# A change to a kernel

A Trainium2 kernel in Tile for eight cores. Each change is traced through the code before it is run; then its result is given, and at the end why.

## The inputs

From the reference program:

~~~python
D_MODEL = 1024
BATCH = 1
SEQ = 1024
DEPTH = 1
HEAD_DIM = 64
MIX_WIDTH = D_MODEL
A_WIDTH = MIX_WIDTH // 2
B_WIDTH = MIX_WIDTH - A_WIDTH
A_HEADS = A_WIDTH // HEAD_DIM
B_HEADS = B_WIDTH // (2 * HEAD_DIM)
DIL_PATTERNS = ((128, 1), (512, 4), (2048, 16))
BAND_BLOCK = 128
Q_BLOCK = 128
N_EXPERTS = 32
TOP_K = 4
D_FF = D_MODEL
SWIGLU_LIMIT = 7.0
SWIGLU_ALPHA = 1.702
MOE_BLOCK = 128
RMS_EPS = 1e-6
ATTN_SCALE = HEAD_DIM ** -0.5
IN_SIZES = (A_WIDTH, A_WIDTH, A_WIDTH, B_WIDTH, B_WIDTH, B_WIDTH)
IN_WIDTH = sum(IN_SIZES)
IN_SPLITS = tuple(int(v) for v in np.cumsum(IN_SIZES)[:-1])
kernel_name = 'hymba_style_dilated_diffattn_moe_block'
_drawn_inputs = setup_float32
def setup_float32(seed: int = 0) -> dict:
    key = jax.random.key(0)
    ks = jax.random.split(key, 24)
    def nrm(k, shape, scale):
        return jax.random.normal(k, shape, jnp.float32) * scale
    def gain(k, shape):
        return 1.0 + nrm(k, shape, 0.05)
    L = DEPTH
    return {
        'x': nrm(ks[0], (BATCH, SEQ, D_MODEL), 1.0),
        'c': nrm(ks[1], (BATCH, D_MODEL), 1.0),
        'w_ada': nrm(ks[2], (L, D_MODEL, 6 * D_MODEL), 0.5 * D_MODEL ** -0.5),
        'b_ada': nrm(ks[3], (L, 6 * D_MODEL), 0.02),
        'norm1_g': gain(ks[4], (L, D_MODEL)),
        'w_in': nrm(ks[5], (L, D_MODEL, IN_WIDTH), D_MODEL ** -0.5),
        'a_q_norm_g': gain(ks[6], (L, HEAD_DIM)),
        'a_k_norm_g': gain(ks[7], (L, HEAD_DIM)),
        'b_q_norm_g': gain(ks[8], (L, HEAD_DIM)),
        'b_k_norm_g': gain(ks[9], (L, HEAD_DIM)),
        'lambda_q1': nrm(ks[10], (L, HEAD_DIM), 0.1),
        'lambda_k1': nrm(ks[11], (L, HEAD_DIM), 0.1),
        'lambda_q2': nrm(ks[12], (L, HEAD_DIM), 0.1),
        'lambda_k2': nrm(ks[13], (L, HEAD_DIM), 0.1),
        'diff_norm_g': gain(ks[14], (L, 2 * HEAD_DIM)),
        'w_out': nrm(ks[15], (L, MIX_WIDTH, D_MODEL), MIX_WIDTH ** -0.5),
        'norm2_g': gain(ks[16], (L, D_MODEL)),
        'w_router': nrm(ks[17], (L, D_MODEL, N_EXPERTS), D_MODEL ** -0.5),
        'b_router': nrm(ks[18], (L, N_EXPERTS), 0.01),
        'w_gate_up': nrm(ks[19], (L, N_EXPERTS, D_MODEL, 2 * D_FF), D_MODEL ** -0.5),
        'b_gate_up': nrm(ks[20], (L, N_EXPERTS, 2 * D_FF), 0.01),
        'w_down': nrm(ks[21], (L, N_EXPERTS, D_FF, D_MODEL), D_FF ** -0.5),
        'b_down': nrm(ks[22], (L, N_EXPERTS, D_MODEL), 0.01),
    }
def setup_float32(seed=0):
    import zlib
    import numpy as np
    out = dict(_drawn_inputs(seed))
    spreads = {}
    factors = {'norm1_g': 3.248,
     'a_q_norm_g': 8.0,
     'a_k_norm_g': 8.0,
     'b_q_norm_g': 5.846,
     'b_k_norm_g': 5.38,
     'lambda_q1': 200.0,
     'lambda_q2': 72.592,
     'diff_norm_g': 4.256,
     'b_router': 15.411,
     'b_gate_up': 40.199,
     'b_down': 48.97,
     'norm2_g': 3.112,
     'lambda_k2': 8.0}
    for name, (base, spread) in spreads.items():
        noise = np.random.default_rng([zlib.crc32(name.encode()), seed]).standard_normal(out[name].shape)
        drawn = base * np.exp(spread * noise) if base else spread * noise
        out[name] = jnp.asarray(drawn.astype(out[name].dtype))
    for name, factor in factors.items():
        out[name] = (out[name] * factor).astype(out[name].dtype)
    return out
def setup_inputs():
    return {k: jnp.asarray(v).astype(jnp.bfloat16) for k, v in setup_float32(0).items()}
~~~

## The kernel

This version passes the check below. Parts that the changes do not touch are left out, as marked.

~~~python
import numpy as np
from concourse import mybir
import concourse.bass as bass
from concourse.kernels.custom_comms import mesh
G8 = [list(range(8))]
BF = mybir.dt.bfloat16
F16 = mybir.dt.float16
F32 = mybir.dt.float32
I32 = mybir.dt.int32
AF = mybir.ActivationFunctionType
OP = mybir.AluOpType
AX = mybir.AxisListType
ET = mybir.EngineType
NEG = -60000.0
def input_shard_spec():
    ax = ("core_a", "core_b", "hbm")
    return {
        "w_ada": (None, None, ax),
        "b_ada": (None, ax),
        "w_gate_up": (None, ax, None, None),
        "b_gate_up": (None, ax, None),
        "w_down": (None, ax, None, None),
    }
def host_tables():
    i = np.arange(128)
    u = np.arange(1024)
    def lnc(d):
        c = (d >= 0) * ((d <= 128) * 1.0 + ((d % 4 == 0) & (d <= 512)) + (d % 16 == 0))
        return np.where(c > 0, np.log(np.maximum(c, 1)), NEG)
    def caus(d):
        return np.where(d >= 0, 0.0, NEG)
    t = {}
    t["tabA"] = lnc(i[:, None] - (u[None, :] - 896)).astype(np.float16)
    tb = []
    for par in range(2):
        tb.append(caus(par * 128 + i[:, None] - (u[None, :] - 768)))
    t["tabB"] = np.stack(tb).astype(np.float16)
    sl = []
    for r in range(8):
        sa = 2.0 ** -(r + 1)
        sb = 2.0 ** -(2 * (r // 2 + 1))
        sl.append(np.stack([sa * u, sb * u, sb * u])[None])
    t["slrow"] = np.stack(sl).astype(np.float16)
    t["identh"] = np.eye(128).astype(np.float16)
    tri = (i[:, None] < i[None, :]).astype(np.float16)
    t["tri"] = tri
    return t
def kernel(tc, ins, outs):
    nc = tc.nc
    out = outs[0]
    pid = nc.partition_id()
    par = pid % 2
    T = {k: nc.inline_tensor(v, name="ct_" + k) for k, v in host_tables().items()}
    import contextlib
    es = contextlib.ExitStack()
    with es:
        dp = es.enter_context(tc.tile_pool(name="dram", bufs=1, space=bass.MemoryType.DRAM))
        cp = es.enter_context(tc.sbuf_pool(name="const", bufs=1))
        wp = es.enter_context(tc.sbuf_pool(name="wts", bufs=1))
        pools = {}
        def after(a, b):
            tc.add_manual_dep(a.ins, b.ins.name, mybir.DependencyInfo(mybir.DependencyClass.NoSync, mybir.DependencyReason.SCHED_ONLY), reason="issue order")
        phase = contextlib.ExitStack()
        es.enter_context(phase)
        def set_psum(**kw):
            phase.close()
            pools.clear()
            for k, n in kw.items():
                pools[k] = phase.enter_context(tc.tile_pool(name="ps" + k, bufs=n, space=bass.MemoryType.PSUM, reuse_waits="tile"))
        def pA(shape, dt=F32):
            return pools["A"].tile(shape, dt, name="pa", tag="pa")
        def pB(shape, dt=F32):
            return pools["B"].tile(shape, dt, name="pb", tag="pb")
        def pP(shape, dt=F32):
            return pools["P"].tile(shape, dt, name="pp", tag="pp")
        def pS(shape, dt=F32):
            return pools["S"].tile(shape, dt, name="psm", tag="psm")
        def pX(shape, dt=F32):
            return pools["X"].tile(shape, dt, name="px", tag="px")
        set_psum(P=2, X=1, B=1, S=2, T=1, O=1)
        def pT1(shape, dt=F16):
            return pools["T"].tile(shape, dt, name="pt1", tag="pt1")
        def pO(shape, dt=F32):
            return pools["O"].tile(shape, dt, name="po", tag="po")
        mm = nc.tensor.matmul
        V, S, GP = nc.vector, nc.scalar, nc.gpsimd
        hall = dp.tile([1024, 1024], F16, name="hall")
        part = dp.tile([1280, 1024], BF, name="part")
        identh = cp.tile([128, 128], F16, name="identh")
        identb = cp.tile([128, 128], BF, name="identb")
        tri = cp.tile([128, 128], F16, name="tri")
        eps = cp.tile([128, 1], F32, name="eps")
        ones16 = cp.tile([128, 128], F16, name="ones16")
        vrow = cp.tile([128, 128], BF, name="vrow")
        vcol = cp.tile([128, 32], F32, name="vcol")
        vc2 = cp.tile([128, 80], F32, name="vc2")
        gateB = cp.tile([128, 2, 1024], F16, name="gateB")
        x2 = cp.tile([128, 1024], F32, name="x2")
        modc = cp.tile([128, 48], F32, name="modc")
        G2 = cp.tile([128, 8], F32, name="G2")
        V.memset(eps[:], 1e-6)
        V.memset(ones16[:], 1.0)
        vrow2 = cp.tile([128, 128], BF, name="vrow2")
        nc.sync.dma_start(out=identh[:], in_=T["identh"][:, :])
        nc.sync.dma_start(out=vrow[0:8, :], in_=ins["c"][0].rearrange("(a b) -> a b", b=128))
        for nm, r0, n in [("b_ada", 24, 6), ("norm1_g", 8, 8), ("norm2_g", 16, 8)]:
            nc.scalar.dma_start(out=vrow[r0:r0 + n, :], in_=ins[nm][0].rearrange("(a b) -> a b", b=128))
        V.memset(vrow2[:], 0.0)
        nc.gpsimd.dma_start(out=vrow2[0:1, :], in_=ins["diff_norm_g"][0:1, :])
        for k, nm in enumerate(["a_q_norm_g", "a_k_norm_g", "b_q_norm_g", "b_k_norm_g", "lambda_q1", "lambda_k1", "lambda_q2", "lambda_k2"]):
            nc.gpsimd.dma_start(out=vrow2[1 + k:2 + k, 0:64], in_=ins[nm][0:1, :])
        nc.gpsimd.dma_start(out=vrow2[16:80, :], in_=ins["b_gate_up"][0].rearrange("e (a b) -> (e a) b", b=128))
        ap = es.enter_context(contextlib.ExitStack())
        at = ap.enter_context(tc.sbuf_pool(name="att", bufs=1))
        at2 = ap.enter_context(tc.sbuf_pool(name="att2", bufs=2))
        e0 = ap.enter_context(tc.sbuf_pool(name="xw", bufs=1))
        e1s = ap.enter_context(contextlib.ExitStack())
        e1 = e1s.enter_context(tc.sbuf_pool(name="early", bufs=1))
        wada = e1.tile([128, 8, 768], BF, name="wada", tag="r2")
        wsrc = ins["w_ada"][0].rearrange("(k p) n -> p k n", p=128)
        for h in range(2):
            nc.sync.dma_start(out=wada[:, 4 * h:4 * h + 4, :], in_=wsrc[:, 4 * h:4 * h + 4, :])
        wq = []
        def wload(out, in_, lim=3):
            d = nc.sync.dma_start(out=out, in_=in_)
            if len(wq) >= lim:
                tc.add_manual_dep(d.ins, wq[-lim].ins.name, mybir.DependencyInfo(mybir.DependencyClass.Sync, mybir.DependencyReason.DATA), reason="few loads in flight")
            wq.append(d)
            return d
        xw = e0.tile([128, 8, 1024], BF, name="xw", tag="xw")
        xsb = xw
        xsrc = ins["x"][0].rearrange("(t p) d -> p t d", p=128)
        wload(xsb[:, 0:2, :], xsrc[:, 0:2, :])
        wraw = e1.tile([128, 8, 576], BF, name="wraw")
        wi = ins["w_in"][0].rearrange("(k p) n -> p k n", p=128)
        hB = pid // 2
        wload(wraw[:, :, 0:64], wi[:, :, bass.ds(pid * 64, 64)], 2)
        wload(wraw[:, :, 64:128], wi[:, :, bass.ds(pid * 64 + 512, 64)], 2)
        wload(wraw[:, :, 256:320], wi[:, :, bass.ds(pid * 64 + 1024, 64)], 2)
        wload(wraw[:, :, 128:256], wi[:, :, bass.ds(hB * 128 + 2048, 128)], 2)
        wload(wraw[:, :, 320:448], wi[:, :, bass.ds(hB * 128 + 2560, 128)], 2)
        wload(wraw[:, :, 448:576], wi[:, :, bass.ds(hB * 128 + 1536, 128)], 2)
        wload(xsb[:, 2:4, :], xsrc[:, 2:4, :], 2)
        kT = at.tile([128, 3, 1024], F16, name="kT")
        V.memset(kT[64:128, :, :], 0.0)
        wload(out=kT[64:65, :, :], in_=T["slrow"][bass.ds(pid, 1), 0, :, :])
        tabA = at.tile([128, 1024], F16, name="tabA")
        tabB = at.tile([128, 1024], F16, name="tabB")
        wload(out=tabA[:], in_=T["tabA"][:, :])
        wload(out=tabB[:], in_=T["tabB"][bass.ds(par, 1), :, :].rearrange("o p n -> p (o n)"))
        wload(out=tri[:], in_=T["tri"][:, :])
        gu_t, dn_t = {}, {}
        def load_gu(e, pool, tag):
            gu = pool.tile([128, 8, 2048], BF, name="gu", tag=tag)
            gs = ins["w_gate_up"][0, e].rearrange("(k p) n -> p k n", p=128)
            for h in range(8):
                wload(gu[:, h, :], gs[:, h, :])
            gu_t[e] = gu
        def load_dn(e, pool, tag, lim=3):
            dn = pool.tile([128, 8, 1024], BF, name="dn", tag=tag)
            ds_ = ins["w_down"][0, e].rearrange("(k p) n -> p k n", p=128)
            for h in range(4):
                wload(dn[:, 2 * h:2 * h + 2, :], ds_[:, 2 * h:2 * h + 2, :], lim)
            dn_t[e] = dn
        bdn = cp.tile([32, 1024], BF, name="bdn")
        wr = cp.tile([128, 8, 32], BF, name="wr")
        wload(out=wr[:], in_=ins["w_router"][0].rearrange("(k p) n -> p k n", p=128))
        brr = cp.tile([1, 32], BF, name="brr")
        wload(out=brr[:], in_=ins["b_router"][0:1, :])
        wload(out=bdn[:], in_=ins["b_down"][0])
        xmine = cp.tile([128, 1024], BF, name="xmine")
        wload(out=xmine[:], in_=ins["x"][0, bass.ds(pid * 128, 128), :])
        for h in range(2, 4):
            wload(xsb[:, 2 * h:2 * h + 2, :], xsrc[:, 2 * h:2 * h + 2, :])
        load_gu(0, wp, "gu0")
        dn_t[0] = wp.tile([128, 8, 1024], BF, name="dn", tag="dn0")
        gu_t[1] = wp.tile([128, 8, 2048], BF, name="gu", tag="gu1")
        pieces = []
        for h in range(4):
            pieces.append((dn_t[0][:, 2 * h:2 * h + 2, :], ins["w_down"][0, 0].rearrange("(k p) n -> p k n", p=128)[:, 2 * h:2 * h + 2, :]))
        for h in range(8):
            pieces.append((gu_t[1][:, h, :], ins["w_gate_up"][0, 1].rearrange("(k p) n -> p k n", p=128)[:, h, :]))
        wosrc = ins["w_out"][0].rearrange("(k p) n -> p k n", p=128)
        def loads(t):
            wload(xw[:, t, :], wosrc[:, t, :])
            for _ in range(1 + t % 2 if t < 7 else 3):
                if pieces:
                    wload(*pieces.pop(0))
        msch = contextlib.ExitStack()
        V.tensor_copy(identb[:], identh[:])
        qTa = at.tile([128, 1024], F16, name="qTa")
        qTb = at.tile([128, 2, 512], F16, name="qTb")
        vA = at.tile([128, 8, 64], F16, name="vA")
        vB = at.tile([128, 8, 128], F16, name="vB")
# ... lines 195 to 198 left out
        ones32 = at.tile([128, 128], F32, name="ones32")
        GP.memset(ones32[:], 1.0)
        pv = pB([128, 30], BF)
        nc.tensor.transpose(pv[:], vrow[0:30, :], identb[0:30, 0:30])
        V.tensor_copy(vcol[:, 0:30], pv[:])
        sc = at.tile([128, 8], F32, name="sc")
        S.activation(sc[:], vcol[:, 0:8], AF.Exp, scale=-1.0)
        V.tensor_scalar_add(sc[:], sc[:], 1.0)
        V.reciprocal(sc[:], sc[:])
        V.tensor_tensor(out=sc[:], in0=sc[:], in1=vcol[:, 0:8], op=OP.mult)
        c2 = at.tile([128, 8, 2], F16, name="c2")
        V.tensor_copy(c2[:, :, 0], sc[:])
        V.tensor_tensor(out=c2[:, :, 1], in0=sc[:], in1=c2[:, :, 0], op=OP.subtract)
        pm = pB([128, 6, 2])
        for j in range(6):
            for k in range(8):
                mm(pm[:, j, :], lhsT=wada[:, k, j * 128:(j + 1) * 128], rhs=c2[:, k, :], start=(k == 0), stop=(k == 7))
        mloc = at.tile([128, 6], F32, name="mloc")
        V.tensor_reduce(out=mloc[:], in_=pm[:], axis=AX.X, op=OP.add)
        V.tensor_tensor(out=mloc[:], in0=mloc[:], in1=vcol[:, 24:30], op=OP.add)
        mesh.tile_mesh_allgather_device(tc, modc[:].rearrange("p (r f) -> p r f", r=8), mloc[:], "R p f -> S p R f", replica_groups=G8)
        mhalf = cp.tile([128, 8], F32, name="mhalf")
        V.memset(mhalf[:], -0.5)
        ssx = at.tile([128, 8], F32, name="ssx")
        rstd = at.tile([128, 8], F32, name="rstd")
        xT = e1.tile([128, 8, 1024], BF, name="xT")
        xpt = {}
        def xtile(t):
            pt = pX([128, 8, 128], BF)
            for k in range(8):
                nc.tensor.transpose(pt[:, k, :], xsb[:, t, k * 128:(k + 1) * 128], identb[:])
            jk = at2.tile([128, 1024], BF, name="jk", tag="jk", bufs=1)
            S.activation(jk[:], xsb[:, t, :], AF.Square, accum_out=ssx[:, t:t + 1])
            xpt[t] = pt
        def xtile2(t):
            V.tensor_copy(xT[:, :, t * 128:(t + 1) * 128], xpt[t][:])
            GP.tensor_scalar(rstd[:, t:t + 1], ssx[:, t:t + 1], 1.0 / 1024, 1e-6, op0=OP.mult, op1=OP.add)
            GP.tensor_tensor(out=rstd[:, t:t + 1], in0=rstd[:, t:t + 1], in1=mhalf[:, 0:1], op=OP.pow)
            loads(t)
# ... lines 238 to 240 left out
        G1 = at.tile([128, 8], F32, name="G1")
        V.scalar_tensor_tensor(out=G1[:], in0=modc[:, 8:16], scalar=1.0, in1=vcol[:, 8:16], op0=OP.add, op1=OP.mult)
        sh16 = at.tile([128, 16], F16, name="sh16")
        V.tensor_copy(sh16[:, 0:8], modc[:, 0:8])
        ws = e1.tile([128, 8, 576], F16, name="ws", tag="r2")
# ... lines 246 to 250 left out
        bB = e1.tile([128, 576], F32, name="bB")
        def setup1():
            pb1 = pS([128, 448])
            for k in range(8):
                mm(pb1[:], lhsT=sh16[:, k:k + 1].to_broadcast([128, 128]), rhs=wraw[:, k, 0:448], start=(k == 0), stop=(k == 7))
            S.copy(bB[:, 0:448], pb1[:])
            for k in range(8):
                GP.tensor_scalar(ws[:, k, 448:576], wraw[:, k, 448:576], G1[:, k:k + 1], None, op0=OP.mult)
            pb2 = pS([128, 128])
            for k in range(8):
                mm(pb2[:], lhsT=sh16[:, k:k + 1].to_broadcast([128, 128]), rhs=wraw[:, k, 448:576], start=(k == 0), stop=(k == 7))
            S.copy(bB[:, 448:576], pb2[:])
        gq = at.tile([128, 2], F32, name="gq")
        lp = at.tile([128, 2], F32, name="lp")
        le = at.tile([128, 2], F32, name="le")
        nlam = at.tile([128, 1], F32, name="nlam")
        bvA = at.tile([128, 64], F32, name="bvA")
        bvB = at.tile([128, 128], F32, name="bvB")
        mg = at.tile([128, 16], F16, name="mg")
        identf = cp.tile([128, 128], F32, name="identf")
        wrs = at.tile([128, 8, 32], F16, name="wrs")
        rB = at.tile([128, 32], F32, name="rB")
        dg = at.tile([128, 1], F32, name="dg")
# ... lines 274 to 314 left out
        mx = at.tile([128, 16], F32, name="mx")
        lsum = at.tile([128, 16], F32, name="lsum")
        sendA = at.tile([128, 8, 64], F16, name="sendA")
        recvA = at.tile([128, 8, 64], F16, name="recvA")
        sendB = at.tile([128, 8, 128], F16, name="sendB")
        recvB = at.tile([128, 8, 128], F16, name="recvB")
        rstdq = at.tile([128, 4], F32, name="rstdq")
        def proj(t):
# ... lines 323 to 332 left out
            tq = at2.tile([128, 256], F32, name="tq", tag="tq")
# ... lines 334 to 336 left out
            sq = at2.tile([128, 256], F32, name="sq", tag="sq")
            S.activation(sq[:], tq[:], AF.Square)
            yield
            s4 = at2.tile([128, 4], F32, name="s4", tag="s4")
# ... lines 341 to 347 left out
            qn = at2.tile([128, 256], F16, name="qn", tag="qn")
# ... lines 349 to 358 left out
        def projq(s):
# ... lines 360 to 366 left out
            tq = at2.tile([128, 128], F32, name="tqq", tag="tqq")
            V.scalar_tensor_tensor(out=tq[:], in0=pp[:], scalar=rstdq[:, s:s + 1], in1=bB[:, 448:576], op0=OP.mult, op1=OP.add)
            sq = at2.tile([128, 128], F32, name="sqq", tag="sqq")
            S.activation(sq[:], tq[:], AF.Square)
            yield
            s4 = at2.tile([128, 2], F32, name="s4q", tag="s4q")
# ... lines 373 to 377 left out
            qn = at2.tile([128, 128], F16, name="qnq", tag="qnq")
# ... lines 379 to 390 left out
        def attend(kind, idx, c=0):
# ... lines 392 to 398 left out
            mx0 = at2.tile([128, 1], F32, name="mx0", tag="mx0")
# ... lines 400 to 406 left out
            sm = at2.tile([128, 1024], F32, name="sm", tag="sm")
# ... lines 408 to 412 left out
            P = at2.tile([128, 1024], F16, name="P", tag="P")
# ... lines 414 to 419 left out
            PT = at2.tile([128, 8, 128], F16, name="PT", tag="PT")
# ... lines 421 to 427 left out
            rc = at2.tile([128, 1], F32, name="rc", tag="rc")
# ... lines 429 to 432 left out
            if c == 0:
                o0 = at2.tile([128, 128], F32, name="o0", tag="o0")
# ... lines 435 to 439 left out
            od = at2.tile([128, 128], F32, name="od", tag="od")
            V.scalar_tensor_tensor(out=od[:], in0=po[:, 0:128], scalar=rc[:], in1=o0[:], op0=OP.mult, op1=OP.add)
            ss = at2.tile([128, 1], F32, name="ss", tag="ss")
            V.scalar_tensor_tensor(out=o0[:], in0=od[:], scalar=1.0 / 128, in1=od[:], op0=OP.mult, op1=OP.mult, accum_out=ss[:])
            rs = at2.tile([128, 1], F32, name="rs", tag="rs")
# ... lines 445 to 449 left out
        oT = at.tile([128, 8, 128], F16, name="oT")
# ... lines 451 to 465 left out
        def wscale(k):
            GP.tensor_tensor(out=xw[:, k, :].bitcast(F16), in0=xw[:, k, :], in1=gateB[:, 0, :], op=OP.mult)
# ... lines 468 to 506 left out
        e1s.close()
        rw = es.enter_context(tc.sbuf_pool(name="rightw", bufs=1, reuse_waits="tile", side="right"))
        e2 = ap.enter_context(tc.sbuf_pool(name="late", bufs=1, reuse_waits="tile"))
        load_dn(1, rw, "dn1", 1)
        oh23 = rw.tile([128, 16, 128], F16, name="oh23")
        hv = rw.tile([128, 32, 3, 2], F16, name="hv")
        lof = rw.tile([128, 32], F32, name="lof")
        iotaf = rw.tile([128, 128], F16, name="iotaf")
        dummy = rw.tile([128, 2], F32, name="dummy")
        xg0 = [rw.tile([128, 1024], F16, name="xg0%d" % c) for c in range(2)]
        mesh.tile_mesh_alltoall_device(tc, recvB[:], sendB[:], "R p S f -> S p R f", replica_groups=G8)
        rt = e2
        GP.iota(iotaf[:], [[1, 128]], base=-1024, channel_multiplier=0, allow_small_or_imprecise_dtypes=True)
        tk1 = rt.tile([128, 8], F32, name="tk1")
        GP.iota(tk1[:], [[128, 8]], base=1, channel_multiplier=1, allow_small_or_imprecise_dtypes=True)
        GP.iota(dummy[:], [[128, 2]], base=1025, channel_multiplier=1, allow_small_or_imprecise_dtypes=True)
        rb4 = e2.tile([128, 4, 128], F16, name="rb4")
# ... lines 524 to 528 left out
        xh = e2.tile([128, 1024], F16, name="xh")
        s2 = e2.tile([128, 2], F32, name="s2")
        hT = e2.tile([128, 8, 128], F16, name="hT")
        jk = at2.tile([128, 1024], BF, name="jk", tag="jk", bufs=1)
# ... lines 533 to 536 left out
        HS = [slice(0, 512), slice(512, 1024)]
        gt = cp.tile([128, 33], F32, name="gt")
        rs2 = gt[:, 32:33]
        gall = cp.tile([128, 8, 33], F32, name="gall")
        with tc.collective(replica_groups=G8, shared_outs=[gall[:], hall[:]], sems=2) as cc:
# ... lines 542 to 557 left out
            for k in range(8):
                mm(plg[:], lhsT=hT[:, k, :], rhs=wrs[:, k, :], start=(k == 0), stop=(k == 7))
            lg = at.tile([128, 32], F32, name="lg")
            V.scalar_tensor_tensor(out=lg[:], in0=plg[:], scalar=rs2, in1=rB[:], op0=OP.mult, op1=OP.add)
            t8 = at.tile([128, 8], F32, name="t8")
            V.max(t8[:], lg[:])
            nm = at.tile([128, 1], F32, name="nm")
            V.tensor_scalar_mul(nm[:], t8[:, 0:1], -1.0)
            ex = at.tile([128, 32], F32, name="ex")
            S.activation(ex[:], lg[:], AF.Exp, bias=nm[:])
            gs = at.tile([128, 1], F32, name="gs")
            V.scalar_tensor_tensor(out=gt[:, 0:32], in0=lg[:], scalar=t8[:, 3:4], in1=ex[:], op0=OP.is_ge, op1=OP.mult, accum_out=gs[:])
            V.reciprocal(gs[:], gs[:])
            V.tensor_scalar_mul(gt[:, 0:32], gt[:, 0:32], gs[:])
            ig = cc.remote_dma_broadcast_einops(gall[:], gt[:], remote_sem=sg_, repeat="R p f -> S p R f")
            ih += cc.remote_dma_broadcast_einops(hall[:, HS[1]], xh[:, HS[1]], remote_sem=sh_, repeat="R p f -> S (R p) f")
            cc.wait_inc(sg_, ig, acquire=[gall[:]])
            cc.wait_inc(sh_, ih, acquire=[hall[:]])
        Mk = rt.tile([128, 8, 4], F16, name="Mk")
        mine = gall[:, :, bass.ds(pid * 4, 4)]
        V.tensor_scalar(Mk[:], mine, 0.0, None, op0=OP.is_gt)
        pos = pT1([128, 8, 4], F32)
        mm(pos[:].rearrange("p a b -> p (a b)"), lhsT=tri[:], rhs=Mk[:].rearrange("p a b -> p (a b)"), start=True, stop=False)
        for r in range(7):
            mm(pos[:, r + 1:8, :], lhsT=ones16[:], rhs=Mk[:, r:r + 1, :].to_broadcast([128, 7 - r, 4]), start=False, stop=(r == 6))
        pcn = pO([128, 32])
        mm(pcn[:], lhsT=ones16[:], rhs=Mk[:].rearrange("p a b -> p (a b)"), start=True, stop=True)
        Gm = rt.tile([128, 8, 4], F32, name="Gm")
        V.tensor_copy(Gm[:], mine)
        pf = rt.tile([128, 32], F32, name="pf")
        V.scalar_tensor_tensor(out=pf[:], in0=Mk[:].rearrange("p a b -> p (a b)"), scalar=-1024.0, in1=pos[:].rearrange("p a b -> p (a b)"), op0=OP.mult, op1=OP.add)
        oh01 = rt.tile([128, 16, 128], F16, name="oh01")
        av = rt.tile([128, 32, 2], F32, name="av")
        fl = "p a b -> p (a b)"
        V.tensor_scalar(av[:, :, 1], pf[:], -896.0, None, op0=OP.is_ge)
        V.scalar_tensor_tensor(out=lof[:], in0=av[:, :, 1], scalar=-128.0, in1=pf[:], op0=OP.mult, op1=OP.add)
        def onehots(e):
            for r in range(8):
                o = (oh01 if e < 2 else oh23)[:, r * 2 + e % 2, :]
                d = (V if e < 2 else GP).tensor_scalar(o, iotaf[:], lof[:, r * 4 + e:r * 4 + e + 1], None, op0=OP.is_equal)
                if e >= 2:
                    after(d, gath[1, 1][1])
        onehots(0)
        GP.tensor_scalar(av[:, :, 0], pf[:], -896.0, None, op0=OP.is_lt)
        av4 = av[:].rearrange("p (a b) c -> p a b c", b=4)
        GP.tensor_tensor(out=hv[:, :, 0, :].rearrange("p (a b) c -> p a b c", b=4), in0=av4, in1=tk1[:].unsqueeze(2).unsqueeze(3).to_broadcast([128, 8, 4, 2]), op=OP.mult)
        V.tensor_tensor(out=hv[:, :, 1, :], in0=av[:], in1=Gm[:].rearrange(fl).unsqueeze(2).to_broadcast([128, 32, 2]), op=OP.mult)
        V.tensor_tensor(out=hv[:, :, 2, :].rearrange("p (a b) c -> p a b c", b=4), in0=av4,
                        in1=gall[:, :, 32:33].unsqueeze(3).to_broadcast([128, 8, 4, 2]), op=OP.mult)
        iga = cp.tile([128, 4, 2], I32, name="iga")
        isc = cp.tile([128, 4, 2], I32, name="isc")
        inv = cp.tile([128, 4, 2], F32, name="inv")
        gslot = cp.tile([128, 4, 2], F32, name="gslot")
        rslot = cp.tile([128, 4, 2], F32, name="rslot")
        lastmm = [None]
        def table(e, pt):
            for r in range(8):
                d = mm(pt.rearrange(fl), lhsT=(oh01 if e < 2 else oh23)[:, r * 2 + e % 2, :], rhs=hv[:, r * 4 + e, :, :].rearrange(fl), start=(r == 0), stop=(r == 7))
                if e >= 2:
                    after(d, lastmm[0])
            V.tensor_scalar(iga[:, e, :], pt[:, 0, :], -1.0, 0.0, op0=OP.add, op1=OP.max)
            V.tensor_copy(rslot[:, e, :], pt[:, 2, :])
            V.tensor_copy(gslot[:, e, :], pt[:, 1, :])
            V.scalar_tensor_tensor(out=inv[:, e, :], in0=pt[:, 0, :], scalar=0.5, in1=dummy[:], op0=OP.is_lt, op1=OP.mult)
            V.tensor_tensor(out=inv[:, e, :], in0=inv[:, e, :], in1=pt[:, 0, :], op=OP.add)
            V.tensor_scalar_add(isc[:, e, :], inv[:, e, :], -1.0)
        gath = {}
        for e in range(2):
            if e:
                onehots(e)
            ptb = (pX if e == 0 else pT1)([128, 3, 2], F32)
            table(e, ptb[:])
            for c in range(2):
                if e == 0:
                    d = GP.indirect_dma_start(out=xg0[c][:], out_offset=None, in_=hall[:], in_offset=bass.IndirectOffsetOnAxis(ap=iga[:, 0, c:c + 1], axis=0))
                    gath[0, c] = (xg0[c], d)
        cnf = rt.tile([128, 4], F32, name="cnf")
        V.tensor_reduce(out=cnf[:], in_=pcn[:].rearrange("p (a b) -> p b a", b=4), axis=AX.X, op=OP.add)
        cni = cp.tile([1, 4], I32, name="cni")
        V.tensor_scalar(cni[:], cnf[0:1, :], 256.0, 1.0, op0=OP.min, op1=OP.max)
        for h in range(2):
            S.copy(x2[:, HS[h]], pmx[h][:])
        S.activation(nm[:], eps[:], AF.Silu)
        msch.close()
        ap.close()
        mw = es.enter_context(tc.sbuf_pool(name="moew", bufs=1, reuse_waits="tile"))
        mp = es.enter_context(tc.sbuf_pool(name="moe", bufs=2, reuse_waits="tile"))
        set_psum(G=3, T=2, Y=3)
        def pG(shape, dt=F32):
            return pools["G"].tile(shape, dt, name="pg", tag="pg")
        def pT(shape, dt=F16):
            return pools["T"].tile(shape, dt, name="ptt", tag="ptt")
        def pY(shape, dt=F32):
            return pools["Y"].tile(shape, dt, name="py", tag="py")
        def gather(e):
            for c in range(2):
                xg = mp.tile([128, 1024], F16, name="xg", tag="xg", bufs=2)
                d = GP.indirect_dma_start(out=xg[:], out_offset=None, in_=hall[:], in_offset=bass.IndirectOffsetOnAxis(ap=iga[:, e, c:c + 1], axis=0))
                gath[e, c] = (xg, d)
        gather(1)
        wq.append(gath[1, 1][1])
        wq.append(gath[1, 1][1])
        wq.append(gath[1, 1][1])
        bu1 = mp.tile([128, 64], F32, name="bu1", bufs=1)
        V.tensor_scalar_add(bu1[:], vc2[:, 16:80], 1.0)
        g2s = mp.tile([128, 8], F32, name="g2s", bufs=1)
        V.tensor_scalar_mul(g2s[:], modc[:, 40:48], 1.0 / 1.702)
        uts = [mp.tile([128, 256], F16, name="ut%d" % i, bufs=1) for i in range(3)]
        sgs = [mp.tile([128, 256], F16, name="sg%d" % i, bufs=1) for i in range(3)]
        yTs = [mp.tile([128, 8, 256], F16, name="yT%d" % i, bufs=1) for i in range(2)]
        for tl in yTs[1:] + uts + sgs + yTs[:1]:
            V.memset(tl[:], 0.0) if tl is yTs[1] else GP.memset(tl[:], 0.0)
        zsrc = yTs[1][:].rearrange("p a b -> p (a b)").bitcast(BF)
        for h in range(5):
            wload(part[h * 256:(h + 1) * 256, :].rearrange("(p a) n -> p (a n)", a=2), zsrc)
        load_gu(2, mw, "gu2")
        load_dn(2, mw, "dn2")
        XTs = {}
        def xtr(e, c):
            if c == 0:
                XTs[e] = mp.tile([128, 8, 256], BF, name="XT", tag="XT")
            XT = XTs[e]
            xg = gath[e, c][0]
            V.tensor_scalar_mul(xg[:], xg[:], rslot[:, e, c:c + 1])
            px = pT([128, 8, 128])
            for k in range(8):
                nc.tensor.transpose(px[:, k, :], xg[:, k * 128:(k + 1) * 128], identh[:])
            for k in range(8):
                o = XT[:, k, c * 128:(c + 1) * 128]
                if e == 0 and c == 0:
                    S.activation(o, px[:, k, :], AF.Identity, scale=G2[:, k:k + 1], bias=modc[:, 24 + k:25 + k])
                else:
                    V.tensor_scalar(o, px[:, k, :], G2[:, k:k + 1], modc[:, 24 + k:25 + k], op0=OP.mult, op1=OP.add)
        scat = [None]
        def yout(e, c):
            yT = yTs[e % 2]
            pt = pT([128, 8, 128])
            for k in range(8):
                nc.tensor.transpose(pt[:, k, :], yT[:, k, c * 128:(c + 1) * 128], identh[:])
            yb = mp.tile([128, 1024], BF, name="yb", tag="yb", bufs=3)
            if c == 0 and e == 3:
                V.tensor_scalar_mul(yb[:], pt[:].rearrange("p a b -> p (a b)"), gslot[:, e, c:c + 1])
            else:
                S.mul(yb[:], pt[:].rearrange("p a b -> p (a b)"), gslot[:, e, c:c + 1])
            d = GP.indirect_dma_start(out=part[:], out_offset=bass.IndirectOffsetOnAxis(ap=isc[:, e, c:c + 1], axis=0), in_=yb[:], in_offset=None, compute_op=OP.add)
            if c == 1:
                tc.declare_no_dep(d.ins, scat[0].ins, reason="the chunks of one expert are disjoint rows")
            scat[0] = d
        gtT = mp.tile([32, 128], F16, name="gtT", bufs=1)
        base = x2
        def bpart(h):
            if h == 0:
                pgt = pY([128, 256])
                nc.tensor.transpose(pgt[0:32, 0:128], gt[:, 0:32], identf[:])
                S.copy(gtT[:], pgt[0:32, 0:128])
            cs = slice(h * 256, (h + 1) * 256)
            bt = mp.tile([128, 256], F32, name="bt", tag="bt", bufs=2)
            pbd = pY([128, 256])
            mm(pbd[:], lhsT=gtT[:], rhs=bdn[:, cs], start=True, stop=True)
            S.copy(bt[:], pbd[:])
            GP.tensor_tensor(out=bt[:], in0=bt[:], in1=gateB[:, 1, cs], op=OP.mult)
            GP.tensor_tensor(out=base[:, cs], in0=base[:, cs], in1=bt[:], op=OP.add)
        xtr(0, 0)
        xtr(0, 1)
        onehots(2)
        onehots(3)
        SR = {}
        for nm, eng in (("pe", nc.tensor), ("dve", V), ("act", S)):
            vals = [eng.value_load(cni[0:1, e:e + 1], min_val=1, max_val=256) for e in range(4)]
            regs = [eng.shape_register(e) for e in range(4)]
            eng.move_shape(regs, [[(1, v)] for v in vals])
            SR[nm] = regs
        for e in range(4):
            gu, dn = gu_t[e], dn_t[e]
            XT = XTs[e]
            act = mp.tile([128, 8, 256], BF, name="act", tag="act", bufs=1)
            rp, rv, ra = SR["pe"][e], SR["dve"][e], SR["act"][e]
            for m in range(8):
                pgu = pG([128, 2, 256])
                for h in range(2):
                    for k in range(8):
                        lastmm[0] = mm(pgu[:, h, :].shape_from_register(rp), lhsT=gu[:, k, h * 1024 + m * 128:h * 1024 + (m + 1) * 128], rhs=XT[:, k, :].shape_from_register(rp), start=(k == 0), stop=(k == 7))
                bg = vc2[:, 16 + e * 16 + m:17 + e * 16 + m]
                bu = bu1[:, 8 + e * 16 + m:9 + e * 16 + m]
                g = mp.tile([128, 256], F32, name="g", tag="g")
                V.tensor_scalar(g[:].shape_from_register(rv), pgu[:, 0, :].shape_from_register(rv), bg, 7.0, op0=OP.add, op1=OP.min)
                sg, u = sgs[m % 3], uts[m % 3]
                S.activation(sg[:].shape_from_register(ra), g[:].shape_from_register(ra), AF.Silu, scale=1.702)
                V.tensor_scalar(u[:].shape_from_register(rv), pgu[:, 1, :].shape_from_register(rv), bu, 8.0, op0=OP.add, op1=OP.min)
                V.scalar_tensor_tensor(out=act[:, m, :], in0=u[:], scalar=-6.0, in1=sg[:], op0=OP.max, op1=OP.mult)
                if e == 1 and m in (4, 5, 6, 7):
                    bpart(m - 4)
                if e == 0 and m in (6, 7):
                    ptb = pY([128, 256])
                    table(m - 4, ptb[:, 0:6].rearrange("p (a b) -> p a b", b=2))
                if m == 1 and e > 0:
                    yout(e - 1, 0)
                if m == 2 and e > 0:
                    yout(e - 1, 1)
            if e == 0:
                load_gu(3, wp, "gu0")
            if e < 3:
                xtr(e + 1, 0)
                xtr(e + 1, 1)
            if e < 2:
                gather(e + 2)
            yT = yTs[e % 2]
            for m in range(8):
                py = pY([128, 256])
                for k in range(8):
                    mm(py[:].shape_from_register(rp), lhsT=dn[:, k, m * 128:(m + 1) * 128], rhs=act[:, k, :].shape_from_register(rp), start=(k == 0), stop=(k == 7))
                S.activation(yT[:, m, :].shape_from_register(ra), py[:].shape_from_register(ra), AF.Identity, scale=g2s[:, m:m + 1])
            if e == 0:
                load_dn(3, wp, "dn0")
        yout(3, 0)
        yout(3, 1)
        rf = mw.tile([128, 2, 8, 1024], BF, name="rf", tag="gu2")
        recv, fall = rf[:, 0], rf[:, 1]
        fin = mp.tile([128, 1024], BF, name="fin", tag="yb", bufs=3)
        with tc.collective(replica_groups=G8, shared_outs=[recv], sems=2) as cc:
            sems = list(cc.sems)
            incs = [cc.remote_dma_broadcast_einops(recv[:, :, hs], part[0:1024, hs], remote_sem=sm, rearrange="R (S p) n -> S p R n") for hs, sm in zip(HS, sems)]
            for hs, sm, inc in zip(HS, sems, incs):
                cc.wait_inc(sm, inc, acquire=[recv[:, :, hs]])
        for hs in HS:
            ps = pG([128, 512])
            for r in range(8):
                mm(ps[:], lhsT=identb[:], rhs=recv[:, r, hs], start=(r == 0), stop=(r == 7))
            V.tensor_tensor(out=fin[:, hs], in0=ps[:], in1=base[:, hs], op=OP.add)
        osrc = out[0].rearrange("(r p) f -> p r f", p=128)
        with tc.collective(replica_groups=G8, shared_outs=[fall], sems=2) as cc:
            sems = list(cc.sems)
            incs = [cc.remote_dma_broadcast_einops(fall[:, :, hs], fin[:, hs], remote_sem=sm, repeat="R p f -> S p R f") for hs, sm in zip(HS, sems)]
            for hs, sm, inc in zip(HS, sems, incs):
                cc.wait_inc(sm, inc, acquire=[fall[:, :, hs]])
        for hs in HS:
            nc.sync.dma_start(out=osrc[:, :, hs], in_=fall[:, :, hs])
~~~

## The check

Each version is built for the chip and then run in the instruction-level simulator with its race detector on. The run must end, and the outputs must be finite and agree with the reference within bounds. A version can fail by a data race, a semaphore race, a deadlock, NaN or inf, wrong values, a read of memory that it has not written, or a refusal by the build. The simulator fills memory that was never written with NaN and refuses most reads of bytes that still belong to an earlier tile. Tile gives a tile its slot at its first write; tiles of one tag take their slots in the order in which the code first writes them, while other ready work may be reordered; a deadlock over slots is found when the kernel is built.

## Change 1, to the kernel above

~~~diff
--- before.py
+++ after.py
@@ -12,6 +12,7 @@
 AX = mybir.AxisListType
 ET = mybir.EngineType
 NEG = -60000.0
+CAP = 256
 def input_shard_spec():
     ax = ("core_a", "core_b", "hbm")
     return {
@@ -150,17 +151,19 @@
         wload(out=tabB[:], in_=T["tabB"][bass.ds(par, 1), :, :].rearrange("o p n -> p (o n)"))
         wload(out=tri[:], in_=T["tri"][:, :])
         gu_t, dn_t = {}, {}
-        def load_gu(e, pool, tag):
+        def load_gu(e, pool, tag, src=None):
             gu = pool.tile([128, 8, 2048], BF, name="gu", tag=tag)
-            gs = ins["w_gate_up"][0, e].rearrange("(k p) n -> p k n", p=128)
+            gs = ins["w_gate_up"][0, e if src is None else src].rearrange("(k p) n -> p k n", p=128)
+            ld = wload if src is None else (lambda o, i, lim=3: nc.sync.dma_start(out=o, in_=i))
             for h in range(8):
-                wload(gu[:, h, :], gs[:, h, :])
+                ld(gu[:, h, :], gs[:, h, :])
             gu_t[e] = gu
-        def load_dn(e, pool, tag, lim=3):
+        def load_dn(e, pool, tag, lim=3, src=None):
             dn = pool.tile([128, 8, 1024], BF, name="dn", tag=tag)
-            ds_ = ins["w_down"][0, e].rearrange("(k p) n -> p k n", p=128)
+            ds_ = ins["w_down"][0, e if src is None else src].rearrange("(k p) n -> p k n", p=128)
+            ld = wload if src is None else (lambda o, i, lim=3: nc.sync.dma_start(out=o, in_=i))
             for h in range(4):
-                wload(dn[:, 2 * h:2 * h + 2, :], ds_[:, 2 * h:2 * h + 2, :], lim)
+                ld(dn[:, 2 * h:2 * h + 2, :], ds_[:, 2 * h:2 * h + 2, :], lim)
             dn_t[e] = dn
         bdn = cp.tile([32, 1024], BF, name="bdn")
         wr = cp.tile([128, 8, 32], BF, name="wr")
@@ -631,7 +634,7 @@
                 if e == 0:
                     d = GP.indirect_dma_start(out=xg0[c][:], out_offset=None, in_=hall[:], in_offset=bass.IndirectOffsetOnAxis(ap=iga[:, 0, c:c + 1], axis=0))
                     gath[0, c] = (xg0[c], d)
-        cnf = rt.tile([128, 4], F32, name="cnf")
+        cnf = cp.tile([128, 4], F32, name="cnf")
         V.tensor_reduce(out=cnf[:], in_=pcn[:].rearrange("p (a b) -> p b a", b=4), axis=AX.X, op=OP.add)
         cni = cp.tile([1, 4], I32, name="cni")
         V.tensor_scalar(cni[:], cnf[0:1, :], 256.0, 1.0, op0=OP.min, op1=OP.max)
@@ -721,6 +724,86 @@
         xtr(0, 1)
         onehots(2)
         onehots(3)
+        thr = mp.tile([1, 6], F32, name="thr", bufs=1)
+        GP.iota(thr[:], [[128, 6]], base=CAP, channel_multiplier=0, allow_small_or_imprecise_dtypes=True)
+        ext = mp.tile([1, 4, 6], F32, name="ext", bufs=1)
+        xch = mp.tile([1, 8], I32, name="xch", bufs=1)
+        xcf = mp.tile([1, 8], F32, name="xcf", bufs=1)
+        def extras():
+            V.tensor_tensor(out=ext[:], in0=cnf[0:1, :].unsqueeze(2).to_broadcast([1, 4, 6]), in1=thr[:].unsqueeze(1).to_broadcast([1, 4, 6]), op=OP.is_gt)
+            V.tensor_reduce(out=xcf[:, 0:4], in_=ext[:], axis=AX.X, op=OP.add)
+            V.tensor_reduce(out=xcf[:, 4:5], in_=xcf[:, 0:4], axis=AX.X, op=OP.add)
+            V.tensor_copy(xch[:, 0:5], xcf[:, 0:5])
+        def overflow():
+            lo = mp.tile([128, 32], F32, name="lo", bufs=1)
+            Mo = mp.tile([128, 8, 4], F16, name="Mo", bufs=1)
+            hs3 = mp.tile([128, 32, 3], F16, name="hs3", bufs=1)
+            xq = mp.tile([128, 3], F32, name="xq", bufs=1)
+            xi = mp.tile([128, 2], I32, name="xi", bufs=1)
+            V.tensor_scalar(Mo[:], gall[:, :, bass.ds(pid * 4, 4)], 0.0, None, op0=OP.is_gt)
+            V.tensor_tensor(out=hs3[:], in0=hv[:, :, :, 0], in1=hv[:, :, :, 1], op=OP.add)
+            po_ = pY([128, 256])
+            pq = po_[:, 0:32].rearrange("p (a b) -> p a b", b=4)
+            mm(po_[:, 0:32], lhsT=tri[:], rhs=Mo[:].rearrange(fl), start=True, stop=False)
+            for r in range(7):
+                mm(pq[:, r + 1:8, :], lhsT=ones16[:], rhs=Mo[:, r:r + 1, :].to_broadcast([128, 7 - r, 4]), start=False, stop=(r == 6))
+            V.scalar_tensor_tensor(out=lo[:], in0=Mo[:].rearrange(fl), scalar=-1024.0, in1=po_[:, 0:32], op0=OP.mult, op1=OP.add)
+            V.tensor_scalar_add(lo[:], lo[:], -float(CAP))
+            for e in range(4):
+                nx = nc.values_load(xch[0:1, e:e + 1], min_val=0, max_val=6)
+                with tc.If(nx > 0):
+                    load_gu(4, wp, "gu1", e)
+                    load_dn(4, rw, "dn1", src=e)
+                    gu, dn = gu_t[4], dn_t[4]
+                    lc = mp.tile([128, 8], F32, name="lc", bufs=1)
+                    V.tensor_copy(lc[:], lo[:].rearrange("p (a b) -> p a b", b=4)[:, :, e])
+                    with tc.For_i(0, nx, 1):
+                        ob = oh23
+                        for r in range(8):
+                            V.tensor_scalar(ob[:, r, :], iotaf[:], lc[:, r:r + 1], None, op0=OP.is_equal)
+                        pt = pY([128, 256])
+                        for r in range(8):
+                            mm(pt[:, 0:3], lhsT=ob[:, r, :], rhs=hs3[:, r * 4 + e, :], start=(r == 0), stop=(r == 7))
+                        V.tensor_copy(xq[:], pt[:, 0:3])
+                        V.tensor_scalar(xi[:, 0:1], xq[:, 0:1], -1.0, 0.0, op0=OP.add, op1=OP.max)
+                        xg = xg0[1]
+                        GP.indirect_dma_start(out=xg[:], out_offset=None, in_=hall[:], in_offset=bass.IndirectOffsetOnAxis(ap=xi[:, 0:1], axis=0))
+                        inv1 = mp.tile([128, 1], F32, name="inv1", bufs=1)
+                        V.scalar_tensor_tensor(out=inv1[:], in0=xq[:, 0:1], scalar=0.5, in1=dummy[:, 0:1], op0=OP.is_lt, op1=OP.mult)
+                        V.tensor_tensor(out=inv1[:], in0=inv1[:], in1=xq[:, 0:1], op=OP.add)
+                        V.tensor_scalar_add(xi[:, 1:2], inv1[:], -1.0)
+                        V.tensor_scalar_add(lc[:], lc[:], -128.0)
+                        V.tensor_scalar_mul(xg[:], xg[:], xq[:, 2:3])
+                        px = pT([128, 8, 128])
+                        for k in range(8):
+                            nc.tensor.transpose(px[:, k, :], xg[:, k * 128:(k + 1) * 128], identh[:])
+                        XT = xg0[0][:].bitcast(BF).rearrange("p (a b) -> p a b", b=128)
+                        for k in range(8):
+                            V.tensor_scalar(XT[:, k, 0:128], px[:, k, :], G2[:, k:k + 1], modc[:, 24 + k:25 + k], op0=OP.mult, op1=OP.add)
+                        act = mp.tile([128, 8, 256], BF, name="act", tag="act", bufs=1)
+                        for m in range(8):
+                            pgu = pG([128, 2, 256])
+                            for h in range(2):
+                                for k in range(8):
+                                    mm(pgu[:, h, 0:128], lhsT=gu[:, k, h * 1024 + m * 128:h * 1024 + (m + 1) * 128], rhs=XT[:, k, 0:128], start=(k == 0), stop=(k == 7))
+                            g = mp.tile([128, 256], F32, name="g", tag="g")
+                            V.tensor_scalar(g[:, 0:128], pgu[:, 0, 0:128], vc2[:, 16 + e * 16 + m:17 + e * 16 + m], 7.0, op0=OP.add, op1=OP.min)
+                            sg, u = sgs[m % 3], uts[m % 3]
+                            S.activation(sg[:, 0:128], g[:, 0:128], AF.Silu, scale=1.702)
+                            V.tensor_scalar(u[:, 0:128], pgu[:, 1, 0:128], bu1[:, 8 + e * 16 + m:9 + e * 16 + m], 8.0, op0=OP.add, op1=OP.min)
+                            V.scalar_tensor_tensor(out=act[:, m, 0:128], in0=u[:, 0:128], scalar=-6.0, in1=sg[:, 0:128], op0=OP.max, op1=OP.mult)
+                        yT = yTs[1]
+                        for m in range(8):
+                            py = pY([128, 256])
+                            for k in range(8):
+                                mm(py[:, 0:128], lhsT=dn[:, k, m * 128:(m + 1) * 128], rhs=act[:, k, 0:128], start=(k == 0), stop=(k == 7))
+                            S.activation(yT[:, m, 0:128], py[:, 0:128], AF.Identity, scale=g2s[:, m:m + 1])
+                        pt2 = pT([128, 8, 128])
+                        for k in range(8):
+                            nc.tensor.transpose(pt2[:, k, :], yT[:, k, 0:128], identh[:])
+                        yb = mp.tile([128, 1024], BF, name="yb", tag="yb", bufs=3)
+                        S.mul(yb[:], pt2[:].rearrange("p a b -> p (a b)"), xq[:, 1:2])
+                        GP.indirect_dma_start(out=part[:], out_offset=bass.IndirectOffsetOnAxis(ap=xi[:, 1:2], axis=0), in_=yb[:], in_offset=None, compute_op=OP.add)
         SR = {}
         for nm, eng in (("pe", nc.tensor), ("dve", V), ("act", S)):
             vals = [eng.value_load(cni[0:1, e:e + 1], min_val=1, max_val=256) for e in range(4)]
@@ -728,6 +811,10 @@
             eng.move_shape(regs, [[(1, v)] for v in vals])
             SR[nm] = regs
         for e in range(4):
+            if e == 3:
+                ov = nc.values_load(xch[0:1, 4:5], min_val=0, max_val=24)
+                with tc.If(ov > 0):
+                    overflow()
             gu, dn = gu_t[e], dn_t[e]
             XT = XTs[e]
             act = mp.tile([128, 8, 256], BF, name="act", tag="act", bufs=1)
@@ -750,6 +837,8 @@
                 if e == 0 and m in (6, 7):
                     ptb = pY([128, 256])
                     table(m - 4, ptb[:, 0:6].rearrange("p (a b) -> p a b", b=2))
+                if e == 0 and m == 3:
+                    extras()
                 if m == 1 and e > 0:
                     yout(e - 1, 0)
                 if m == 2 and e > 0:
~~~

### Trace

1. Hunks in order.
   - `CAP = 256`: a new constant.
   - `load_gu`/`load_dn`: a `src` argument. With it set, the loads use plain `nc.sync.dma_start` and skip `wq`.
   - `cnf` moves from `rt` to `cp`.
   - New `mp` tiles `thr`, `ext`, `xch`, `xcf`, and new functions `extras()` and `overflow()`. The latter touches tags `gu1`, `dn1`, `act`, `g`, `yb`, the PSUM tags of G, T and Y, and `oh23`, `xg0`, `yTs[1]`, `sgs`, `uts`, `hall`, `part`.
   - At `e == 3`: a load of `xch[0:1, 4:5]` and `tc.If(ov > 0): overflow()`.
   - At `e == 0`, `m == 3`: `extras()`.

2. `load_gu`/`load_dn`. Calls without `src` resolve to `e` and `wload`, so the old loads are unchanged. Does skipping `wq` matter? `wload` adds a manual Sync dependency on an earlier load. The conditional loads neither receive such an edge nor append to `wq`, and every `wload` call precedes the If, so no manual edge crosses the block. The lambda accepts the third argument `lim`. Closed.

3. `cnf`. It was in `rt = e2`, which belongs to `ap`, and `ap.close()` ends it. `extras()` reads `cnf[0:1, :]` afterwards. With `cnf = cp.tile(...)` the bytes live to the end, and the tensor_reduce from `pcn` writes all of them. The move is sufficient.

4. Other names read late. `hv`, `oh23`, `iotaf`, `dummy` and `xg0` are in `rw`, entered on `es`, not `ap`. `tri`, `ones16`, `gall`, `modc`, `G2`, `vc2` and `identh` are in `cp`; `bu1`, `g2s`, `sgs`, `uts` and `yTs` are in `mp`. `Mk` was in `rt`, and `overflow()` rebuilds it as `Mo` from `gall`. `fl` is a plain string. `pY`, `pT` and `pG` belong to the current PSUM phase. No closed pool is read.

5. `extras()`. The iota gives `thr` = 256, 384, 512, 640, 768, 896. For a count of 256 no compare is true, so 0 trips; 257 gives 1; 1024 gives 6. This matches the ceiling of (count-256)/128. `xcf[:, 0:4]` is written before the second reduce, and `xcf[:, 0:5]` before the copy to `xch[:, 0:5]`. Columns 5 to 7 are never read. Reductions are F32. The limits 6 and 24 hold.

6. Selection in `overflow()`. `lo = pos - 1024*Mo - 256`, while `iotaf` holds -1024 to -897, exact in F16. A selected token at position 256 gives -1024, matching column 0. Position 383 gives -897, column 127.
   - Middle trip: after `lc -= 128` twice, position 512 matches column 0.
   - Last trip, the sixth: 640 subtracted, so 896 to 1023 match.
   - Can an unselected token match? Its `lo` is at least -256, so in the sixth trip at least -896, just above -897. The seventh subtraction is followed by no read.
   - Positions below 256 start below -1024 and only fall.

7. `hs3 = hv[..., 0] + hv[..., 1]`. `av[:, :, 0]` is `pf < -896` and `av[:, :, 1]` is `pf >= -896`, so exactly one is 1. The sums are token+1, gate and the third value unchanged. Both `hv` halves are written before the phase change. Empty rows give 0: the gather index clamps to row 0, the scatter row becomes 1024+p, inside the 1280 rows of `part`, and the gate is 0.

8. Weight slots. `load_gu(4, wp, "gu1", e)` reuses expert 1's slot, and `dn1` likewise. Their readers are the matmuls of `e == 1`, complete in program order two experts before the If. Expert 3 reads `gu0` and `dn0`. Inside `overflow()` each expert's load is preceded by the previous expert's readers. No slot waits on an instruction after the If.

9. Does the branch destroy data still needed? Expert 2's output sits in `yTs[0]`, read by `yout(2, c)` after the If; the branch writes `yTs[1]`, whose expert 1 content went out during `e == 2`. `xg0` was last read in `xtr(0, c)`, and `oh23` in the tables of experts 2 and 3 during `e == 0`. `XTs[3]` is not touched. For expert 3, columns above its count hold finite stale values, and their gate slot is 0.

10. Rotating tags. `act` has one slot; expert 2's readers are finished in program order before the branch, and expert 3's tile comes after it. The `g` tag, `yb` with 3 slots, G with 3, T with 2 and Y with 3 are all consumed within the body: `po_` is read into `lo`, `pt` into `xq`, `py` into `yT`. With these consumed within the body, the cycle over slots left to look for here is a tile held open across the If with its release behind it; `XTs[3]` is such a tile, but its tag is not used in the branch. No cycle.

11. DRAM ordering. `yout(2, 0)` follows the branch's scatters to `part` and carries a tracked dependency. `yout(2, 1)` drops only its edge to `yout(2, 0)`. The gather from `hall` reads only. An accumulating DMA must wait for an earlier access of the same bytes, as the Trainium skill's DMA page says; Tile supplies that wait, and by default the back edge of a `For_i` is a full barrier.

12. Operand legality. The vector operations with two SBUF inputs all start at partition 0, so there are no differing quadrants. `px` and `pt2` are 8*128*2 = 2048 bytes, one bank. The group in `po_` opens once with `start=True` and ends at r = 6. `XT` is `xg0[0]` bitcast to BF, 1024 elements as [8, 128]. Gpsimd sees no PSUM.

13. Space, in bytes per partition rounded up to 32, for the expert phase.
   - `cp`, printed tiles: 17,088 with `cnf`.
   - `wp`: 32,768 + 16,384 + 32,768 = 81,920.
   - `rw`: 16,384 + 4,096 + 384 + 128 + 256 + 32 + 4,096 = 25,376.
   - `mw`: 32,768 + 16,384 = 49,152.
   - `mp` before: `xg` 4,096, `bu1` and `g2s` 288, `uts` and `sgs` 3,072, `yTs` 8,192, `XT` 8,192, `yb` 6,144, `gtT` 256, `bt` 2,048, `act` 4,096, `g` 2,048 = 38,432.
   - New in `mp`: `thr` 32, `ext` 96, `xch` 32, `xcf` 32, `lo` 128, `Mo` 64, `hs3` 192, `xq`, `xi`, `lc` and `inv1` 128 = 704.
   - Sum: 17,088 + 81,920 + 25,376 + 49,152 + 39,136 = 212,672. The Trainium skill's SBUF page gives about 208 KiB usable, 212,992. That leaves a few hundred bytes at most. Lines left out could hold a further `cp` tile, which cannot be seen; on the printed lines it fits. The reuse of `xg0`, `oh23` and `yTs[1]` keeps the growth this small.

14. Control flow. All engines read `xch` by `values_load` after `extras()` wrote it during `e == 0`. Nested loads, Ifs and `For_i` add a few registers per engine beside the shape registers; the printed lines set no limit. The shape registers are not rewritten in the branch.

15. Weighing. With capacity 256 already agreeing with the reference, the branch is probably seldom or never taken; taken, its arithmetic traces correctly. The riskiest new access is the overwrite of `gu1` and `dn1` under a conditional, closed by `gu, dn = gu_t[e], dn_t[e]` with expert 3 on `gu0` and `dn0`. The remaining danger is the build: a few hundred bytes at most of visible room, and the nested control flow. The forecast is a pass, with a build refusal for space as the main alternative.

Verdict before the run: it passes the check (chance of passing: 66 in 100).

### Result

The version passed the check.

## Why change 1 passed

A near version deadlocked:

~~~text
concourse.bass_interp.DeadlockException: Deadlock detected!
Tile XT_2917 (needed by I-2817, BassTileConditionalBlock from kernel.py::816) is waiting for a slot of tag 'XT' (without tag= or offset=, a tile's tag is its name) of pool 'moe' (bufs=2); only 1 of that tag's slots is held (by XT_2686), but this control-flow block can't start until as many are free as its body uses.
If the tiles on a line above must be live at the same time, raise bufs= for their tag or give some of them another tag.
Core 0, ins I-4282, InstMatmult from kernel.py::826 deadlocked waiting for instruction I-3804, InstMatmult from kernel.py::788 to start in instruction I-4282
[cut]
~~~

From that version to this one:

~~~diff
--- before.py
+++ after.py
@@ -767,5 +767,5 @@
                         V.tensor_copy(xq[:], pt[:, 0:3])
                         V.tensor_scalar(xi[:, 0:1], xq[:, 0:1], -1.0, 0.0, op0=OP.add, op1=OP.max)
-                        xg = mp.tile([128, 1024], F16, name="xg", tag="xg", bufs=2)
+                        xg = xg0[1]
                         GP.indirect_dma_start(out=xg[:], out_offset=None, in_=hall[:], in_offset=bass.IndirectOffsetOnAxis(ap=xi[:, 0:1], axis=0))
                         inv1 = mp.tile([128, 1], F32, name="inv1", bufs=1)
@@ -778,5 +778,5 @@
                         for k in range(8):
                             nc.tensor.transpose(px[:, k, :], xg[:, k * 128:(k + 1) * 128], identh[:])
-                        XT = mp.tile([128, 8, 256], BF, name="XT", tag="XT")
+                        XT = xg0[0][:].bitcast(BF).rearrange("p (a b) -> p a b", b=128)
                         for k in range(8):
                             V.tensor_scalar(XT[:, k, 0:128], px[:, k, :], G2[:, k:k + 1], modc[:, 24 + k:25 + k], op0=OP.mult, op1=OP.add)
~~~

The near version broke at its branch's use of the two-slot tag `XT`. `xtr(3, 0)` and `xtr(3, 1)` run in the `e == 2` trip and fill `XTs[3]`. Its readers are the gate and up matmuls of the `e == 3` trip, written after `with tc.If(ov > 0): overflow()`, and by the message one of them waits for a matmul inside the block, so one slot stays held across the block.

The near version's body asked for the same tag: `XT = mp.tile([128, 8, 256], BF, name="XT", tag="XT")`, written once per expert. The deciding rule comes from the message: the block "can't start until as many are free as its body uses". With `bufs=2` and one slot held, one was free and did not suffice, so that number is 2. XT_2686 is `XTs[3]`, the only tile of the tag written before the block and read behind it. Its release needs matmuls behind the block, and the block needs its release. Counted from the hunk headers, line 816 is `with tc.If(ov > 0):`, line 826 the gate and up matmul of the expert loop and line 788 that of the branch, so I-4282, behind the block, waits for I-3804, inside it.

This version writes `XT = xg0[0][:].bitcast(BF).rearrange("p (a b) -> p a b", b=128)`: a view of `xg0[0]` with 8 × 128 BF elements, taking no slot of that tag. `xg0[0]` is free for this, since its last earlier reader is `xtr(0, 0)`, before the expert loop. The diff also takes `xg` off its tag, which the message does not name: the tiles of `gather(3)` are last read by `xtr(3, c)` in the `e == 2` trip, so none crosses the block. The other reused tags have no printed tile written before the If and read after it.

On a chip. No chip run of this version is shown, and a pass in the simulator leaves that open.

The trace in hindsight. The forecast was right. Step 10 decided it: `XTs[3]` is held open across the If, "but its tag is not used in the branch", which is what the near version violated. Step 6 is false in "The seventh subtraction is followed by no read": `nx` is at most 6, five subtractions precede the sixth trip and its own is the sixth, so there is no seventh. Step 13's total recounts to 212,672, leaving a few hundred bytes at most on printed tiles; tiles in left-out lines are not in it, and the build now settles that the kernel fits. Its credit to `xg0` for small growth finds no support in the near version, whose `xg` and `XT` used existing tags and added no bytes. Step 15's "seldom or never taken" is a guess the pass does not settle.

To carry over. When a conditional block draws tiles from a rotating tag, compare the slots its body uses with those held by tiles written before the block and read after it; the block cannot start until enough are free.
